# A change to a kernel

A Trainium2 kernel in Tile. Each change is traced through the code before it is run; then its result is given, and at the end why.

## The inputs

From the reference program:

~~~python
D_MODEL = 1024
BATCH = 1
SEQ = 512
DEPTH = 1
MIX_WIDTH = D_MODEL
ATTN_WIDTH = D_MODEL // 2
CONV_WIDTH = MIX_WIDTH - ATTN_WIDTH
HEAD_DIM = 64
N_HEADS = ATTN_WIDTH // HEAD_DIM
ROT_DIM = HEAD_DIM // 4
ROPE_THETA = 500000.0
MOBA_BLOCK = 256
MOBA_TOP_K = 3
Q_CHUNK = 64
CONV_WIDTH_K = 31
D_FF = 4 * D_MODEL
EPS = 1e-6
IN_COLS = 3 * ATTN_WIDTH + 2 * CONV_WIDTH
kernel_name = "hybrid_moba_conformer_parallel_heads"
_drawn_inputs = setup_inputs
def setup_inputs(seed: int = 0) -> dict:
    key = jax.random.key(seed)
    ks = jax.random.split(key, 16)
    f32 = jnp.float32
    L = DEPTH
    nrm = lambda k, shape, fan: jax.random.normal(k, shape, f32) * fan ** -0.5
    return {
        "x": jax.random.normal(ks[0], (BATCH, SEQ, D_MODEL), f32),
        "g_mix_norm": 1.0 + 0.02 * jax.random.normal(ks[1], (L, D_MODEL), f32),
        "w_in": nrm(ks[2], (L, D_MODEL, IN_COLS), D_MODEL),
        "b_glu": 0.02 * jax.random.normal(ks[3], (L, 2 * CONV_WIDTH), f32),
        "w_dw": nrm(ks[4], (L, CONV_WIDTH_K, 1, CONV_WIDTH), CONV_WIDTH_K),
        "b_dw": 0.02 * jax.random.normal(ks[5], (L, CONV_WIDTH), f32),
        "g_conv_ln": 1.0 + 0.02 * jax.random.normal(ks[6], (L, CONV_WIDTH), f32),
        "b_conv_ln": 0.02 * jax.random.normal(ks[7], (L, CONV_WIDTH), f32),
        "w_out": nrm(ks[8], (L, MIX_WIDTH, D_MODEL), MIX_WIDTH),
        "g_mlp_norm": 1.0 + 0.02 * jax.random.normal(ks[9], (L, D_MODEL), f32),
        "w_mlp_in": nrm(ks[10], (L, D_MODEL, D_FF), D_MODEL),
        "w_mlp_out": nrm(ks[11], (L, D_FF, D_MODEL), D_FF),
        "g_final": 1.0 + 0.02 * jax.random.normal(ks[12], (D_MODEL,), f32),
    }
def setup_inputs(seed=0):
    import zlib
    import numpy as np
    out = dict(_drawn_inputs(seed))
    spreads = {}
    factors = {'g_mix_norm': 5.251,
     'b_glu': 17.136,
     'b_dw': 13.095,
     'g_conv_ln': 58.118,
     'b_conv_ln': 22.66,
     'g_mlp_norm': 10.697,
     'g_final': 23.416}
    for name, (base, spread) in spreads.items():
        noise = np.random.default_rng([zlib.crc32(name.encode()), seed]).standard_normal(out[name].shape)
        drawn = base * np.exp(spread * noise) if base else spread * noise
        out[name] = __import__('jax').numpy.asarray(drawn.astype(out[name].dtype))
    for name, factor in factors.items():
        out[name] = (out[name] * factor).astype(out[name].dtype)
    return out
~~~

## The kernel

This version passes the check below. Lines that stand in the diff are not repeated here, as marked.

~~~python
# ... lines 1 to 3 stand in the diff
import concourse.tile as tile
from concourse import mybir
# ... lines 6 to 12 stand in the diff
P = 128
D = 1024
S = 512
NT = S // P
KD = D // P
AW = 512
CW = 512
NH = 8
HD = 64
HALF = 8
DFF = 4096
# ... lines 24 to 31 stand in the diff
C_BLN = 16
# ... lines 33 to 201 stand in the diff
    nc.gpsimd.memset(maskf, 0.0)
    nc.gpsimd.affine_select(maskf, maskf, pattern=[[-1, P]], base=0, channel_multiplier=1,
# ... lines 204 to 261 stand in the diff
            nc.tensor.transpose(cp[:, i * P:(i + 1) * P], accs[i][:, ts], ident)
        st = perm.tile([P, 6], F32, tag="bn", name=f"bn{t}", bufs=2)
# ... lines 264 to 362 stand in the diff
    return np.cos(ang).astype(np.float32), np.sin(ang).astype(np.float32)
def kernel(x, g_mix_norm, w_in, b_glu, w_dw, b_dw, g_conv_ln, b_conv_ln, w_out, g_mlp_norm, w_mlp_in,
           w_mlp_out, g_final):
    import concourse.bacc as bacc
    from concourse.bass_utils import run_bass_kernel_spmd
    def arr(a):
        return np.ascontiguousarray(np.asarray(a))
    pack = np.empty((P, C_END), np.float32)
    pack[:, C_BG:C_BG + 8] = arr(b_glu).reshape(8, P).T
    pack[:, C_BDW:C_BDW + 4] = arr(b_dw).reshape(4, P).T
    pack[:, C_GLN:C_GLN + 4] = arr(g_conv_ln).reshape(4, P).T
    pack[:, C_BLN:C_BLN + 4] = arr(b_conv_ln).reshape(4, P).T
# ... lines 375 to 384 stand in the diff
        "g_mlp": arr(g_mlp_norm).reshape(1, D),
        "w1": arr(w_mlp_in).reshape(D, DFF),
        "w2": arr(w_mlp_out).reshape(DFF, D),
        "g_fin": arr(g_final).reshape(1, D),
    }
    nc = bacc.Bacc("TRN2", target_bir_lowering=False, num_devices=1)
    args = [nc.dram_tensor(n, a.shape, F32, kind="ExternalInput").ap() for n, a in arrays.items()]
    args.append(nc.dram_tensor("out", (S, D), F32, kind="ExternalOutput").ap())
    with tile.TileContext(nc) as tc:
        hybrid_layer(tc, *args)
    r = run_bass_kernel_spmd(nc, [arrays], core_ids=[0])
    return r.results[0]["out"].reshape(1, S, D)
~~~

## The check

Each version is built for the chip and then run in the instruction-level simulator with its race detector on. The run must end, and the outputs must be finite and agree with the reference within bounds. A version can fail by a data race, a semaphore race, a deadlock, NaN or inf, wrong values, a read of memory that it has not written, or a refusal by the build. The simulator fills memory that was never written with NaN and refuses most reads of bytes that still belong to an earlier tile. Tile gives a tile its slot at its first write; tiles of one tag take their slots in the order in which the code first writes them, while other ready work may be reordered; a deadlock over slots is found when the kernel is built.

## Change 1, to the kernel above

~~~diff
--- before.py
+++ after.py
@@ -1,3 +1,4 @@
+from collections import deque
 from contextlib import ExitStack
 import numpy as np
 import concourse.bass as bass
@@ -6,7 +7,6 @@
 from concourse._compat import with_exitstack
 F32 = mybir.dt.float32
 FR = mybir.dt.float32r
-BF = mybir.dt.bfloat16
 AF = mybir.ActivationFunctionType
 OP = mybir.AluOpType
 AX = mybir.AxisListType
@@ -24,8 +24,9 @@
 TAPS = 31
 EPS = 1e-6
 MASKED = -(2.0 ** 127)
-POOL_BLOCKS = (0,)
+POOL_BLOCKS = (0, 2)
 CHUNK = 8
+LAG = 2
 C_BG = 0
 C_BDW = 8
 C_GLN = 12
@@ -33,169 +34,100 @@
 C_WDW = 20
 C_COS = C_WDW + 4 * TAPS
 C_SIN = C_COS + NT * HALF
-C_END = C_SIN + NT * HALF
+C_G = C_SIN + NT * HALF
+C_END = C_G + KD
 @with_exitstack
-def hybrid_layer(ctx: ExitStack, tc: tile.TileContext, x, g_mix, pack, w_in, w_out, g_mlp, w1, w2, g_fin, out):
+def hybrid_layer(ctx: ExitStack, tc: tile.TileContext, x, pack, w_in, w_out, g_mlp, w1, w2, g_fin, out):
     nc = tc.nc
     perm = ctx.enter_context(tc.tile_pool(name="perm", bufs=1))
-    psum = ctx.enter_context(tc.tile_pool(name="psum", bufs=8, space=bass.MemoryType.PSUM))
+    psum = ctx.enter_context(tc.tile_pool(name="psum", bufs=4, space=bass.MemoryType.PSUM))
+    ctx.enter_context(tc.manual_schedule())
+    def acc(name):
+        return psum.tile([P, 512], F32, tag="acc", name=name)
     def bank(name):
         return psum.tile([P, 512], F32, tag="ps", name=name)
     def f32(ap):
         return ap.bitcast(F32)
+    def stat(name):
+        return perm.tile([P, 1], F32, tag="st", name=name, bufs=32)
+    def colblock(w, c):
+        return w[:, c * P:(c + 1) * P].rearrange("(a p) b -> p a b", p=P)
+    def rowpair(w, k, c0):
+        return w[k * P:(k + 2) * P, c0:c0 + 512].rearrange("(a p) b -> p a b", p=P)
+    srcs = []
+    for i in range(4):
+        srcs += [colblock(w_in, 16 + i), colblock(w_in, 12 + i)]
+    for w in range(3):
+        srcs += [rowpair(w_in, k, w * AW) for k in range(0, KD, 2)]
+    for k0 in (0, 4):
+        for hf in range(2):
+            srcs += [rowpair(w_out, k, hf * 512) for k in (k0, k0 + 2)]
+    for c in range(DFF // P // CHUNK):
+        srcs += [colblock(w1, c * CHUNK + b) for b in range(CHUNK)]
+        for hf in range(2):
+            srcs += [rowpair(w2, c * CHUNK + k, hf * 512) for k in range(0, CHUNK, 2)]
+    raws, parts = {}, {}
+    RAW, SPL = 4, 3
+    def load_unit():
+        n = len(raws)
+        if n < len(srcs):
+            raw = perm.tile([P, 1024], F32, tag="raw", name=f"raw{n}", bufs=RAW)
+            nc.sync.dma_start(raw.rearrange("p (a b) -> p a b", a=srcs[n].shape[1]), srcs[n])
+            raws[n] = raw
+    def split_unit(hi_eng=None):
+        n = len(parts)
+        if n < len(srcs):
+            hi = perm.tile([P, 1024], FR, tag="wh", name=f"wh{n}", bufs=SPL)
+            lo = perm.tile([P, 1024], FR, tag="wl", name=f"wl{n}", bufs=SPL)
+            if hi_eng is nc.vector:
+                nc.vector.tensor_copy(hi, raws[n])
+            else:
+                nc.scalar.copy(hi, raws[n])
+            nc.vector.tensor_sub(lo, raws[n], f32(hi))
+            a = srcs[n].shape[1]
+            parts[n] = (hi.rearrange("p (a b) -> p a b", a=a), lo.rearrange("p (a b) -> p a b", a=a))
+            load_unit()
+    nunit = [0]
+    def unit(ahead=2):
+        n = nunit[0]
+        nunit[0] += 1
+        while len(parts) < min(n + 1 + ahead, len(srcs)):
+            split_unit()
+        return parts[n]
+    bgq = {"dve": deque(), "pool": deque()}
+    credit = {"dve": 0.0, "pool": 0.0}
+    share = {"dve": 0.55, "pool": 0.8}
+    def background(us):
+        for e, q in bgq.items():
+            credit[e] += us * share[e]
+            while q and credit[e] >= q[0][0]:
+                cost, fn = q.popleft()
+                credit[e] -= cost
+                fn()
+            if not q:
+                credit[e] = min(credit[e], 0.0)
+    def mm3(ps, sh, sl, mh, ml, first, last):
+        nc.tensor.matmul(ps, sh, mh, start=first, stop=False)
+        nc.tensor.matmul(ps, sh, ml, start=False, stop=False)
+        nc.tensor.matmul(ps, sl, mh, start=False, stop=last)
+        background(3 * mh.shape[-1] / 2400)
+    xt = [perm.tile([P, D], F32, tag="x", name=f"x{t}", bufs=NT) for t in range(NT)]
+    pk = perm.tile([P, C_END], F32, name="pk")
+    for t in range(2):
+        nc.sync.dma_start(xt[t], x[t * P:(t + 1) * P, :])
+    nc.sync.dma_start(pk, pack)
+    load_unit()
+    load_unit()
+    for t in range(2, NT):
+        nc.sync.dma_start(xt[t], x[t * P:(t + 1) * P, :])
+    load_unit()
+    load_unit()
+    mhalf = perm.tile([P, 1], F32, name="mhalf")
+    nc.gpsimd.memset(mhalf, -0.5)
     ident = perm.tile([P, P], F32, name="ident")
     nc.gpsimd.memset(ident, 1.0)
     nc.gpsimd.affine_select(ident, ident, pattern=[[-1, P]], base=0, channel_multiplier=1,
                             compare_op=OP.is_equal, fill=0.0)
-    ones = perm.tile([1, P], F32, name="ones")
-    nc.vector.memset(ones, 1.0)
-    mhalf = perm.tile([P, 1], F32, name="mhalf")
-    nc.vector.memset(mhalf, -0.5)
-    grow = perm.tile([1, D], F32, name="grow")
-    nc.scalar.dma_start(grow, g_mix)
-    pk = perm.tile([P, C_END], F32, name="pk")
-    xt = [perm.tile([P, D], F32, tag="x", name=f"x{t}", bufs=NT) for t in range(NT)]
-    for t in range(NT):
-        nc.sync.dma_start(xt[t], x[t * P:(t + 1) * P, :])
-    gbc = perm.tile([P, D], F32, tag="gbc", name="gmixbc", bufs=1)
-    for s in range(2):
-        gp = bank(f"gp{s}")
-        nc.tensor.matmul(gp, ones, grow[:, s * 512:(s + 1) * 512], start=True, stop=True)
-        nc.scalar.copy(gbc[:, s * 512:(s + 1) * 512], gp)
-    def rsqrt_mean(ssq, n, name, pool):
-        ms = pool.tile([P, 1], F32, tag="st", name=f"ms_{name}", bufs=24)
-        nc.vector.tensor_scalar(ms, ssq, 1.0 / n, EPS, op0=OP.mult, op1=OP.add)
-        r = pool.tile([P, 1], F32, tag="st", name=f"r_{name}", bufs=24)
-        nc.gpsimd.tensor_tensor(r, ms, mhalf, op=OP.pow)
-        return r
-    def stat(name):
-        return perm.tile([P, 1], F32, tag="st", name=name, bufs=24)
-    def load_unit(src, name, eng=None):
-        raw = perm.tile([P, 1024], F32, tag="raw", name=f"raw_{name}", bufs=4)
-        a, b = src.shape[1], src.shape[2]
-        (eng or nc.sync).dma_start(raw.rearrange("p (a b) -> p a b", a=a), src)
-        return raw
-    def split(raw, hi, lo):
-        nc.scalar.copy(hi, raw)
-        nc.vector.tensor_sub(lo, raw, f32(hi))
-    def unit(src, name, eng=None):
-        raw = load_unit(src, name, eng)
-        hi = perm.tile([P, 1024], FR, tag="wh", name=f"wh_{name}", bufs=3)
-        lo = perm.tile([P, 1024], FR, tag="wl", name=f"wl_{name}", bufs=3)
-        split(raw, hi, lo)
-        a = src.shape[1]
-        return (hi.rearrange("p (a b) -> p a b", a=a), lo.rearrange("p (a b) -> p a b", a=a))
-    def colblock(w, c):
-        return w[:, c * P:(c + 1) * P].rearrange("(a p) b -> p a b", p=P)
-    def rowpair(w, k, c0):
-        return w[k * P:(k + 2) * P, c0:c0 + 512].rearrange("(a p) b -> p a b", p=P)
-    def mm3(ps, sh, sl, mh, ml, first, last):
-        nc.tensor.matmul(ps, sh, mh, start=first, stop=False)
-        nc.tensor.matmul(ps, sh, ml, start=False, stop=False)
-        nc.tensor.matmul(ps, sl, mh, start=False, stop=last)
-    def transposed_split(src, hiT, loT, t, name):
-        for b in range(2):
-            tp = bank(f"tp_{name}_{b}")
-            for j in range(4):
-                c = 4 * b + j
-                nc.tensor.transpose(tp[:, j * P:(j + 1) * P], src[:, c * P:(c + 1) * P], ident)
-            h = hiT[:, 4 * b:4 * b + 4, t * P:(t + 1) * P]
-            l = loT[:, 4 * b:4 * b + 4, t * P:(t + 1) * P]
-            tv = tp.rearrange("p (a b) -> p a b", a=4)
-            nc.scalar.copy(h, tv)
-            nc.vector.tensor_sub(l, tv, f32(h))
-    phA = ExitStack()
-    pa = phA.enter_context(tc.tile_pool(name="pa", bufs=1))
-    xh = perm.tile([P, KD, S], FR, tag="xh", name="xh")
-    xl = perm.tile([P, KD, S], FR, tag="xl", name="xl")
-    for t in range(NT):
-        junk = perm.tile([P, D], BF, tag="junk", name=f"junk{t}")
-        ssq = stat(f"ssq{t}")
-        nc.scalar.activation(junk, xt[t], AF.Square, accum_out=ssq)
-        r = rsqrt_mean(ssq, D, f"n1{t}", perm)
-        xn = pa.tile([P, D], F32, tag="ptah", name=f"xn{t}", bufs=2)
-        nc.vector.scalar_tensor_tensor(xn, xt[t], r, gbc, op0=OP.mult, op1=OP.mult)
-        transposed_split(xn, xh, xl, t, f"x{t}")
-    nc.scalar.dma_start(pk, pack)
-    hins, accs = [], []
-    for i in range(4):
-        zs = []
-        for s in (1, 0):
-            c = 3 * AW // P + s * 4 + i
-            wh, wl = unit(colblock(w_in, c), f"u{i}{s}")
-            ps = bank(f"u{i}{s}")
-            for k in range(KD):
-                mm3(ps, wh[:, k], wl[:, k], xh[:, k], xl[:, k], k == 0, k == KD - 1)
-            zs.append(ps)
-        sg = pa.tile([P, S], F32, tag="sg", name=f"sg{i}", bufs=2)
-        nc.scalar.activation(sg, zs[0], AF.Sigmoid, bias=pk[:, C_BG + 4 + i:C_BG + 5 + i])
-        hin = pa.tile([P, TAPS - 1 + S], F32, tag="hin", name=f"hin{i}", bufs=4)
-        nc.vector.memset(hin[:, 0:TAPS - 1], 0.0)
-        nc.vector.scalar_tensor_tensor(hin[:, TAPS - 1:], zs[1], pk[:, C_BG + i:C_BG + i + 1], sg,
-                                       op0=OP.add, op1=OP.mult)
-        hins.append(hin)
-    def wtap(i, j):
-        c = C_WDW + i * TAPS + j
-        return pk[:, c:c + 1]
-    def conv(i):
-        acc = pa.tile([P, S], F32, tag="acc", name=f"acc{i}", bufs=4)
-        hin = hins[i]
-        if i in POOL_BLOCKS:
-            nc.gpsimd.tensor_scalar(acc, hin[:, 0:S], wtap(i, 0), pk[:, C_BDW + i:C_BDW + i + 1],
-                                    op0=OP.mult, op1=OP.add)
-            for j in range(1, TAPS):
-                tmp = pa.tile([P, S], F32, tag="ctmp", name=f"ct{i}_{j}", bufs=1)
-                nc.gpsimd.tensor_scalar(tmp, hin[:, j:j + S], wtap(i, j), 1.0, op0=OP.mult, op1=OP.mult)
-                nc.gpsimd.tensor_tensor(acc, acc, tmp, op=OP.add)
-        else:
-            nc.vector.tensor_scalar(acc, hin[:, 0:S], wtap(i, 0), pk[:, C_BDW + i:C_BDW + i + 1],
-                                    op0=OP.mult, op1=OP.add)
-            for j in range(1, TAPS):
-                nc.vector.scalar_tensor_tensor(acc, hin[:, j:j + S], wtap(i, j), acc, op0=OP.mult, op1=OP.add)
-        accs.append(acc)
-    qTh = pa.tile([P, 4, S], FR, name="qTh")
-    qTl = pa.tile([P, 4, S], FR, name="qTl")
-    kTh = pa.tile([P, 4, S], FR, name="kTh")
-    kTl = pa.tile([P, 4, S], FR, name="kTl")
-    vh = pa.tile([P, NT, AW], FR, name="vh")
-    vl = pa.tile([P, NT, AW], FR, name="vl")
-    for w, nm in ((0, "q"), (1, "k"), (2, "v")):
-        banks = [bank(f"{nm}{t}") for t in range(NT)]
-        for kp in range(0, KD, 2):
-            wh, wl = unit(rowpair(w_in, kp, w * AW), f"{nm}{kp}")
-            for kk in range(2):
-                k = kp + kk
-                for t in range(NT):
-                    ts = slice(t * P, (t + 1) * P)
-                    mm3(banks[t], xh[:, k, ts], xl[:, k, ts], wh[:, kk], wl[:, kk], k == 0, k == KD - 1)
-        for t in range(NT):
-            if nm == "v":
-                nc.scalar.copy(vh[:, t], banks[t])
-                nc.vector.tensor_sub(vl[:, t], banks[t], f32(vh[:, t]))
-                continue
-            qf = pa.tile([P, AW], F32, tag="qf", name=f"{nm}f{t}", bufs=2)
-            nc.scalar.activation(qf, banks[t], AF.Copy, scale=HD ** -0.5 if nm == "q" else 1.0)
-            qv = qf.rearrange("p (h d) -> p h d", h=NH)
-            cos = pk[:, C_COS + t * HALF:C_COS + (t + 1) * HALF].unsqueeze(1).to_broadcast([P, NH, HALF])
-            sin = pk[:, C_SIN + t * HALF:C_SIN + (t + 1) * HALF].unsqueeze(1).to_broadcast([P, NH, HALF])
-            rt = pa.tile([P, 4, NH, HALF], F32, tag="rope", name=f"rp{nm}{t}", bufs=2)
-            x1, x2 = qv[:, :, 0:HALF], qv[:, :, HALF:2 * HALF]
-            nc.gpsimd.tensor_tensor(rt[:, 0], x1, cos, op=OP.mult)
-            nc.gpsimd.tensor_tensor(rt[:, 1], x2, sin, op=OP.mult)
-            nc.gpsimd.tensor_tensor(rt[:, 2], x2, cos, op=OP.mult)
-            nc.gpsimd.tensor_tensor(rt[:, 3], x1, sin, op=OP.mult)
-            nc.gpsimd.tensor_tensor(x1, rt[:, 0], rt[:, 1], op=OP.subtract)
-            nc.gpsimd.tensor_tensor(x2, rt[:, 2], rt[:, 3], op=OP.add)
-            tp = bank(f"tp{nm}{t}")
-            for p in range(4):
-                nc.tensor.transpose(tp[:, p * P:(p + 1) * P], qf[:, p * P:(p + 1) * P], ident)
-            h, l = (qTh, qTl) if nm == "q" else (kTh, kTl)
-            tv = tp.rearrange("p (a b) -> p a b", a=4)
-            hs, ls = h[:, :, t * P:(t + 1) * P], l[:, :, t * P:(t + 1) * P]
-            nc.scalar.copy(hs, tv)
-            nc.vector.tensor_sub(ls, tv, f32(hs))
-    for i in range(4):
-        conv(i)
     identr = perm.tile([P, P], FR, name="identr")
     nc.vector.tensor_copy(identr, ident)
     maskf = perm.tile([P, P], F32, name="maskf")
@@ -204,58 +136,231 @@
                             compare_op=OP.is_ge, fill=MASKED)
     maskr = perm.tile([P, P], FR, name="maskr")
     nc.vector.tensor_copy(maskr, maskf)
-    mixh = perm.tile([P, KD, S], FR, tag="xh", name="mixh")
-    mixl = perm.tile([P, KD, S], FR, tag="xl", name="mixl")
-    for p in range(4):
-        for hh in range(2):
-            r0 = hh * HD
-            rows = slice(r0, r0 + HD)
-            pAh = pa.tile([P, 2, S], FR, tag="ptah", name=f"pah{p}{hh}", bufs=2)
-            pAl = pa.tile([P, 2, S], FR, tag="ptal", name=f"pal{p}{hh}", bufs=2)
-            pBh = pa.tile([P, 2, S // 2], FR, tag="ptbh", name=f"pbh{p}{hh}", bufs=2)
-            pBl = pa.tile([P, 2, S // 2], FR, tag="ptbl", name=f"pbl{p}{hh}", bufs=2)
-            for qt in range(NT):
-                n = (qt + 1) * P
-                qs = slice(qt * P, (qt + 1) * P)
-                sp = bank(f"s{p}{hh}{qt}")
-                qh, ql = qTh[rows, p, qs], qTl[rows, p, qs]
-                kh, kl = kTh[rows, p, 0:n], kTl[rows, p, 0:n]
-                nc.tensor.matmul(sp[:, 0:n], qh, kh, start=True, stop=False)
-                nc.tensor.matmul(sp[:, 0:n], qh, kl, start=False, stop=False)
-                nc.tensor.matmul(sp[:, 0:n], ql, kh, start=False, stop=False)
-                nc.tensor.matmul(sp[:, qs], identr, maskr, start=False, stop=True)
-                nm = stat(f"nm{p}{hh}{qt}")
-                nc.vector.tensor_reduce(nm, sp[:, 0:n], AX.X, OP.max, negate=True)
-                pr = pa.tile([P, S], F32, tag="pr", name=f"pr{p}{hh}{qt}", bufs=2)
-                sm = stat(f"sm{p}{hh}{qt}")
-                nc.scalar.activation(pr[:, 0:n], sp[:, 0:n], AF.Exp, bias=nm, accum_out=sm)
-                rs = stat(f"rs{p}{hh}{qt}")
-                nc.vector.reciprocal(rs, sm)
-                nc.gpsimd.tensor_scalar(pr[:, 0:n], pr[:, 0:n], rs, 1.0, op0=OP.mult, op1=OP.mult)
-                tp = bank(f"pt{p}{hh}{qt}")
-                for j in range(qt + 1):
-                    nc.tensor.transpose(tp[:, j * P:(j + 1) * P], pr[:, j * P:(j + 1) * P], ident)
-                tv = tp.rearrange("p (a b) -> p a b", a=4)
-                na = min(qt + 1, 2)
-                nc.scalar.copy(pAh[:, 0:na, qs], tv[:, 0:na])
-                nc.vector.tensor_sub(pAl[:, 0:na, qs], tv[:, 0:na], f32(pAh[:, 0:na, qs]))
-                if qt >= 2:
-                    bs = slice((qt - 2) * P, (qt - 1) * P)
-                    nc.scalar.copy(pBh[:, 0:qt - 1, bs], tv[:, 2:qt + 1])
-                    nc.vector.tensor_sub(pBl[:, 0:qt - 1, bs], tv[:, 2:qt + 1], f32(pBh[:, 0:qt - 1, bs]))
-            op = bank(f"o{p}{hh}")
-            cs = slice(p * P, (p + 1) * P)
-            for j in range(NT):
-                q0 = j * P
-                if j < 2:
-                    mh, ml = pAh[:, j, q0:], pAl[:, j, q0:]
-                else:
-                    mh, ml = pBh[:, j - 2, q0 - S // 2:], pBl[:, j - 2, q0 - S // 2:]
-                mm3(op[:, q0:], vh[:, j, cs], vl[:, j, cs], mh, ml, j == 0, j == NT - 1)
-            nc.scalar.copy(mixh[rows, p], op[rows])
-            nc.vector.tensor_sub(mixl[rows, p], op[rows], f32(mixh[rows, p]))
-    cbanks = [bank(f"cb{i}") for i in range(4)]
-    for t in range(NT):
+    def rsqrt_of(ssq, scale, add, name):
+        ms = stat(f"ms_{name}")
+        nc.gpsimd.tensor_scalar(ms, ssq, scale, add, op0=OP.mult, op1=OP.add)
+        r = stat(f"r_{name}")
+        nc.gpsimd.tensor_tensor(r, ms, mhalf, op=OP.pow)
+        return r
+    phA = ExitStack()
+    pa = phA.enter_context(tc.tile_pool(name="pa", bufs=1))
+    xh = perm.tile([P, KD, S], FR, tag="xh", name="xh")
+    xl = perm.tile([P, KD, S], FR, tag="xl", name="xl")
+    def norm1(t):
+        xn = pa.tile([P, D], F32, tag="ptah", name=f"xn{t}", bufs=2)
+        ssq = stat(f"ssq{t}")
+        nc.scalar.activation(xn, xt[t], AF.Square, accum_out=ssq)
+        r = rsqrt_of(ssq, 1.0 / D, EPS, f"n1{t}")
+        nc.vector.tensor_scalar(xn, xt[t], r, None, op0=OP.mult)
+        return xn
+    def transpose_half(xns, hf):
+        banks = [acc(f"tx{hf}{b}") for b in range(4)]
+        for s in range(2):
+            for c in range(KD):
+                nc.tensor.transpose(banks[c // 2][:, (c % 2) * 256 + s * P:(c % 2) * 256 + (s + 1) * P],
+                                    xns[s][:, c * P:(c + 1) * P], ident)
+        for c in range(KD):
+            tp = banks[c // 2][:, (c % 2) * 256:(c % 2 + 1) * 256]
+            g = pk[:, C_G + c:C_G + c + 1]
+            h, l = xh[:, c, hf * 256:(hf + 1) * 256], xl[:, c, hf * 256:(hf + 1) * 256]
+            nc.scalar.activation(h, tp, AF.Copy, scale=g)
+            nc.vector.scalar_tensor_tensor(l, tp, g, f32(h), op0=OP.mult, op1=OP.subtract)
+    def block(ps, w, mh, ml, cols=slice(0, S)):
+        for k in range(KD):
+            mm3(ps[:, cols], w[0][:, k], w[1][:, k], mh[:, k, cols], ml[:, k, cols], k == 0, k == KD - 1)
+    H0, H1 = slice(0, S // 2), slice(S // 2, S)
+    xns = [norm1(0), norm1(1)]
+    split_unit()
+    transpose_half(xns, 0)
+    split_unit()
+    xns = [norm1(2), norm1(3)]
+    hins, accs = {}, {}
+    def wtap(i, j):
+        c = C_WDW + i * TAPS + j
+        return pk[:, c:c + 1]
+    def conv_dve(i, j):
+        if j == 0:
+            nc.vector.tensor_scalar(accs[i], hins[i][:, 0:S], wtap(i, 0), pk[:, C_BDW + i:C_BDW + i + 1],
+                                    op0=OP.mult, op1=OP.add)
+        else:
+            nc.vector.scalar_tensor_tensor(accs[i], hins[i][:, j:j + S], wtap(i, j), accs[i],
+                                           op0=OP.mult, op1=OP.add)
+    def conv_pool(i, j):
+        if j == 0:
+            nc.gpsimd.tensor_scalar(accs[i], hins[i][:, 0:S], wtap(i, 0), pk[:, C_BDW + i:C_BDW + i + 1],
+                                    op0=OP.mult, op1=OP.add)
+        else:
+            tmp = pa.tile([P, S], F32, tag="ctmp", name=f"ct{i}_{j}", bufs=2)
+            nc.scalar.activation(tmp, hins[i][:, j:j + S], AF.Copy, scale=wtap(i, j))
+            nc.gpsimd.tensor_tensor(accs[i], accs[i], tmp, op=OP.add)
+    def glu(i, zg, za):
+        sg = pa.tile([P, S], F32, tag="sg", name=f"sg{i}", bufs=1)
+        nc.scalar.activation(sg, zg, AF.Sigmoid, bias=pk[:, C_BG + 4 + i:C_BG + 5 + i])
+        hin = pa.tile([P, TAPS - 1 + S], F32, tag="hin", name=f"hin{i}", bufs=4)
+        nc.gpsimd.memset(hin[:, 0:TAPS - 1], 0.0)
+        nc.vector.scalar_tensor_tensor(hin[:, TAPS - 1:], za, pk[:, C_BG + i:C_BG + i + 1], sg,
+                                       op0=OP.add, op1=OP.mult)
+        hins[i] = hin
+        accs[i] = pa.tile([P, S], F32, tag="acc", name=f"acc{i}", bufs=4)
+        e, fn, cost = ("pool", conv_pool, 1.3) if i in POOL_BLOCKS else ("dve", conv_dve, 0.67)
+        for j in range(TAPS):
+            bgq[e].append((cost, lambda i=i, j=j: fn(i, j)))
+    z = [bank(f"u{n}") for n in range(3)]
+    w = [unit(0), unit(1)]
+    block(z[0], w[0], xh, xl, H0)
+    block(z[1], w[1], xh, xl, H0)
+    transpose_half(xns, 1)
+    w.append(unit(0))
+    block(z[2], w[2], xh, xl, H0)
+    for n in range(3):
+        block(z[n], w[n], xh, xl, H1)
+        if n == 1:
+            glu(0, z[0], z[1])
+            split_unit()
+    for n in range(3, 8):
+        zn = bank(f"u{n}")
+        block(zn, unit(), xh, xl)
+        z.append(zn)
+        if n % 2:
+            glu(n // 2, z[n - 1], z[n])
+    qTh = pa.tile([P, 4, S], FR, name="qTh")
+    qTl = pa.tile([P, 4, S], FR, name="qTl")
+    kTh = pa.tile([P, 4, S], FR, name="kTh")
+    kTl = pa.tile([P, 4, S], FR, name="kTl")
+    vh = pa.tile([P, NT, AW], FR, name="vh")
+    vl = pa.tile([P, NT, AW], FR, name="vl")
+    def kmajor(banks, mh, ml, k, w, kk, first, last):
+        for t in range(NT):
+            ts = slice(t * P, (t + 1) * P)
+            mm3(banks[t], mh[:, k, ts], ml[:, k, ts], w[0][:, kk], w[1][:, kk], first, last)
+    def rope(nm, t, ps):
+        qf = pa.tile([P, AW], F32, tag="qf", name=f"{nm}f{t}", bufs=2)
+        nc.scalar.activation(qf, ps, AF.Copy, scale=HD ** -0.5 if nm == "q" else 1.0)
+        qv = qf.rearrange("p (h d) -> p h d", h=NH)
+        cos = pk[:, C_COS + t * HALF:C_COS + (t + 1) * HALF].unsqueeze(1).to_broadcast([P, NH, HALF])
+        sin = pk[:, C_SIN + t * HALF:C_SIN + (t + 1) * HALF].unsqueeze(1).to_broadcast([P, NH, HALF])
+        rt = pa.tile([P, 4, NH, HALF], F32, tag="rope", name=f"rp{nm}{t}", bufs=1)
+        x1, x2 = qv[:, :, 0:HALF], qv[:, :, HALF:2 * HALF]
+        nc.vector.tensor_tensor(rt[:, 0], x1, cos, op=OP.mult)
+        nc.vector.tensor_tensor(rt[:, 1], x2, sin, op=OP.mult)
+        nc.vector.tensor_tensor(rt[:, 2], x2, cos, op=OP.mult)
+        nc.vector.tensor_tensor(rt[:, 3], x1, sin, op=OP.mult)
+        nc.vector.tensor_tensor(x1, rt[:, 0], rt[:, 1], op=OP.subtract)
+        nc.vector.tensor_tensor(x2, rt[:, 2], rt[:, 3], op=OP.add)
+        return qf
+    def rope_transpose(nm, t, qf):
+        tp = bank(f"tp{nm}{t}")
+        for p in range(4):
+            nc.tensor.transpose(tp[:, p * P:(p + 1) * P], qf[:, p * P:(p + 1) * P], ident)
+        h, l = (qTh, qTl) if nm == "q" else (kTh, kTl)
+        tv = tp.rearrange("p (a b) -> p a b", a=4)
+        hs, ls = h[:, :, t * P:(t + 1) * P], l[:, :, t * P:(t + 1) * P]
+        nc.scalar.copy(hs, tv)
+        nc.vector.tensor_sub(ls, tv, f32(hs))
+    def project(nm, late):
+        banks = [acc(f"{nm}{t}") for t in range(NT)]
+        for kp in range(0, KD, 2):
+            w = unit()
+            for kk in range(2):
+                kmajor(banks, xh, xl, kp + kk, w, kk, kp + kk == 0, kp + kk == KD - 1)
+                if late:
+                    late.popleft()()
+        return banks
+    def roped(nm, banks):
+        late = deque()
+        first = [rope(nm, 0, banks[0]), rope(nm, 1, banks[1])]
+        def go(t):
+            rope_transpose(nm, t, first[t])
+            if t + 2 < NT:
+                first.append(rope(nm, t + 2, banks[t + 2]))
+        for t in range(NT):
+            late.append(lambda t=t: go(t))
+        return late
+    qb = project("q", deque())
+    kb = project("k", roped("q", qb))
+    late = roped("k", kb)
+    vb = [acc(f"v{t}") for t in range(NT)]
+    fill = deque()
+    def add_fill(ready, banks, mh, ml, k, w, kk, first, last):
+        for t in range(NT):
+            ts = slice(t * P, (t + 1) * P)
+            fill.append((ready, lambda t=t, ts=ts: mm3(banks[t], mh[:, k, ts], ml[:, k, ts], w[0][:, kk], w[1][:, kk],
+                                                       first, last)))
+    for kp in range(0, KD, 2):
+        w = unit() if kp < 4 else None
+        for kk in range(2):
+            k = kp + kk
+            if kp < 4:
+                kmajor(vb, xh, xl, k, w, kk, k == 0, False)
+                late.popleft()()
+    slots = [(h, qt) for h in range(NH) for qt in range(NT)]
+    probs, pT = {}, {}
+    def scores(h, qt):
+        p, r0 = h // 2, (h % 2) * HD
+        rows = slice(r0, r0 + HD)
+        n = (qt + 1) * P
+        qs = slice(qt * P, (qt + 1) * P)
+        sp = bank(f"s{h}{qt}")
+        qh, ql = qTh[rows, p, qs], qTl[rows, p, qs]
+        kh, kl = kTh[rows, p, 0:n], kTl[rows, p, 0:n]
+        nc.tensor.matmul(sp[:, 0:n], qh, kh, start=True, stop=False)
+        nc.tensor.matmul(sp[:, 0:n], qh, kl, start=False, stop=False)
+        nc.tensor.matmul(sp[:, 0:n], ql, kh, start=False, stop=False)
+        nc.tensor.matmul(sp[:, qs], identr, maskr, start=False, stop=True)
+        background(n * 3 / 2400)
+        nm = stat(f"nm{h}{qt}")
+        nc.vector.tensor_reduce(nm, sp[:, 0:n], AX.X, OP.max, negate=True)
+        return sp, nm
+    def softmax(h, qt, sp, nm):
+        n = (qt + 1) * P
+        pr = pa.tile([P, S], F32, tag="pr", name=f"pr{h}{qt}", bufs=LAG + 1)
+        sm = stat(f"sm{h}{qt}")
+        nc.scalar.activation(pr[:, 0:n], sp[:, 0:n], AF.Exp, bias=nm, accum_out=sm)
+        rs = stat(f"rs{h}{qt}")
+        nc.vector.reciprocal(rs, sm)
+        nc.gpsimd.tensor_scalar(pr[:, 0:n], pr[:, 0:n], rs, 1.0, op0=OP.mult, op1=OP.mult)
+        probs[h, qt] = pr
+    def prob_transpose(h, qt):
+        if qt == 0:
+            pT[h] = [pa.tile([P, 2, S], FR, tag="ptah", name=f"pah{h}", bufs=2),
+                     pa.tile([P, 2, S], FR, tag="ptal", name=f"pal{h}", bufs=2),
+                     pa.tile([P, 2, S // 2], FR, tag="ptbh", name=f"pbh{h}", bufs=2),
+                     pa.tile([P, 2, S // 2], FR, tag="ptbl", name=f"pbl{h}", bufs=2)]
+        pr = probs.pop((h, qt))
+        tp = bank(f"pt{h}{qt}")
+        for j in range(qt + 1):
+            nc.tensor.transpose(tp[:, j * P:(j + 1) * P], pr[:, j * P:(j + 1) * P], ident)
+        background((qt + 1) * 0.107)
+        return tp
+    def prob_split(h, qt, tp):
+        pAh, pAl, pBh, pBl = pT[h]
+        qs = slice(qt * P, (qt + 1) * P)
+        tv = tp.rearrange("p (a b) -> p a b", a=4)
+        na = min(qt + 1, 2)
+        nc.scalar.copy(pAh[:, 0:na, qs], tv[:, 0:na])
+        nc.vector.tensor_sub(pAl[:, 0:na, qs], tv[:, 0:na], f32(pAh[:, 0:na, qs]))
+        if qt >= 2:
+            bs = slice((qt - 2) * P, (qt - 1) * P)
+            nc.scalar.copy(pBh[:, 0:qt - 1, bs], tv[:, 2:qt + 1])
+            nc.vector.tensor_sub(pBl[:, 0:qt - 1, bs], tv[:, 2:qt + 1], f32(pBh[:, 0:qt - 1, bs]))
+    mix = {}
+    def values(h):
+        p, r0 = h // 2, (h % 2) * HD
+        rows = slice(r0, r0 + HD)
+        pAh, pAl, pBh, pBl = pT.pop(h)
+        op = bank(f"o{h}")
+        cs = slice(p * P, (p + 1) * P)
+        for j in range(NT):
+            q0 = j * P
+            if j < 2:
+                mh, ml = pAh[:, j, q0:], pAl[:, j, q0:]
+            else:
+                mh, ml = pBh[:, j - 2, q0 - S // 2:], pBl[:, j - 2, q0 - S // 2:]
+            mm3(op[:, q0:], vh[:, j, cs], vl[:, j, cs], mh, ml, j == 0, j == NT - 1)
+        nc.scalar.copy(mix["h"][rows, p], op[rows])
+        nc.vector.tensor_sub(mix["l"][rows, p], op[rows], f32(mix["h"][rows, p]))
+    ys = {}
+    def ln_stats(t):
         ts = slice(t * P, (t + 1) * P)
         cp = bank(f"cp{t}")
         for i in range(4):
@@ -264,99 +369,193 @@
         nc.vector.bn_stats(st, cp)
         mv = perm.tile([P, 2], F32, tag="mv", name=f"mv{t}", bufs=2)
         nc.vector.bn_aggr(mv, st)
-        r = rsqrt_mean(mv[:, 1:2], 1.0, f"ln{t}", perm)
-        y = pa.tile([P, CW], F32, tag="hin", name=f"y{t}", bufs=4)
-        nc.vector.tensor_scalar(y, cp, mv[:, 0:1], r, op0=OP.subtract, op1=OP.mult)
-        for i in range(4):
-            nc.tensor.transpose(cbanks[i][:, ts], y[:, i * P:(i + 1) * P], ident)
-    for i in range(4):
-        sw = pa.tile([P, S], F32, tag="sg", name=f"sw{i}", bufs=2)
+        r = rsqrt_of(mv[:, 1:2], 1.0, EPS, f"ln{t}")
+        ys[t] = pa.tile([P, CW], F32, tag="hin", name=f"y{t}", bufs=4)
+        nc.vector.tensor_scalar(ys[t], cp, mv[:, 0:1], r, op0=OP.subtract, op1=OP.mult)
+    y0, y1 = [], []
+    units_v = [unit(0), unit(1)]
+    for n in range(2):
+        for kk in range(2):
+            k = 4 + 2 * n + kk
+            add_fill(0, vb, xh, xl, k, units_v[n], kk, False, k == KD - 1)
+    wo = {}
+    nslots = len(slots)
+    live = {}
+    for i in range(nslots + 4):
+        if i == 4:
+            share["dve"], share["pool"] = 0.3, 0.6
+        if i < nslots:
+            live[i] = scores(*slots[i])
+        tp = prob_transpose(*slots[i - LAG]) if LAG <= i < nslots + LAG else None
+        if i < nslots:
+            softmax(*slots[i], *live.pop(i))
+        if tp is not None:
+            prob_split(*slots[i - LAG], tp)
+        n = 2 if i < 8 else 1
+        while n and fill and fill[0][0] <= i:
+            fill.popleft()[1]()
+            n -= 1
+        if i == 7:
+            while fill:
+                fill.popleft()[1]()
+            for t in range(NT):
+                nc.scalar.copy(vh[:, t], vb[t])
+                nc.vector.tensor_sub(vl[:, t], vb[t], f32(vh[:, t]))
+            mix["h"] = perm.tile([P, KD, S], FR, tag="xh", name="mixh")
+            mix["l"] = perm.tile([P, KD, S], FR, tag="xl", name="mixl")
+            y0 = [acc(f"y0{t}") for t in range(NT)]
+        if i >= 7 and (i - 7) % 4 == 0:
+            h = (i - 7) // 4
+            values(h)
+            if h == 1:
+                wo[0] = unit(1)
+            if h == 5:
+                wo[2] = unit(1)
+            if h % 2 and h < 6:
+                add_fill(i + 2, y0, mix["h"], mix["l"], h // 2, wo[h // 2 // 2 * 2], h // 2 % 2, h == 1, False)
+        if i == 20:
+            while bgq["dve"] or bgq["pool"]:
+                share["dve"] = share["pool"] = 1.0
+                background(1.0)
+        if i in (22, 24, 26, 28):
+            ln_stats((i - 22) // 2)
+    while fill:
+        fill.popleft()[1]()
+    cbanks = {}
+    def ln_back(i):
+        cbanks[i] = bank(f"cb{i}")
+        for t in range(NT):
+            nc.tensor.transpose(cbanks[i][:, t * P:(t + 1) * P], ys[t][:, i * P:(i + 1) * P], ident)
+    def swish(i):
+        sw = pa.tile([P, S], F32, tag="sg", name=f"sw{i}", bufs=1)
         nc.scalar.activation(sw, cbanks[i], AF.Silu, bias=pk[:, C_BLN + i:C_BLN + i + 1],
                              scale=pk[:, C_GLN + i:C_GLN + i + 1])
-        nc.scalar.copy(mixh[:, 4 + i], sw)
-        nc.vector.tensor_sub(mixl[:, 4 + i], sw, f32(mixh[:, 4 + i]))
+        nc.vector.tensor_copy(mix["h"][:, 4 + i], sw)
+        nc.vector.tensor_sub(mix["l"][:, 4 + i], sw, f32(mix["h"][:, 4 + i]))
+    def omm(ps, k, t, w, kk, first, last):
+        ts = slice(t * P, (t + 1) * P)
+        mm3(ps, mix["h"][:, k, ts], mix["l"][:, k, ts], w[0][:, kk], w[1][:, kk], first, last)
+    ln_back(0)
+    ln_back(1)
+    swish(0)
+    swish(1)
+    for t in range(NT):
+        omm(y0[t], 3, t, wo[2], 1, False, False)
+    ln_back(2)
+    ln_back(3)
+    swish(2)
+    swish(3)
+    w = [unit(0), unit(1)]
+    for t in range(NT):
+        ps = bank(f"y1{t}")
+        y1.append(ps)
+        for k in range(4):
+            omm(ps, k, t, w[k // 2], k % 2, k == 0, False)
     phA.close()
     pm = ctx.enter_context(tc.tile_pool(name="pm", bufs=1, reuse_waits="tile"))
     gml = perm.tile([P, D], F32, tag="gbc", name="gmlpbc", bufs=1)
-    nc.sync.dma_start(gml, bass.AP(tensor=g_mlp.tensor, offset=g_mlp.offset, ap=[[0, P], [1, D]]))
-    banks = [bank(f"y0{t}") for t in range(NT)]
-    for kp in range(0, KD, 2):
-        wh, wl = unit(rowpair(w_out, kp, 0), f"wo{kp}")
+    nc.scalar.dma_start(gml, bass.AP(tensor=g_mlp.tensor, offset=g_mlp.offset, ap=[[0, P], [1, D]]))
+    c0 = {}
+    def half_ssq(t, name):
+        hn = pm.tile([P, D], F32, tag="ostage", name=f"{name}{t}", bufs=2)
+        ssq = stat(f"ssq0{name}{t}")
+        nc.scalar.activation(hn[:, 0:512], xt[t][:, 0:512], AF.Square, accum_out=ssq)
+        c0[t] = stat(f"c0{name}{t}")
+        nc.gpsimd.tensor_scalar(c0[t], ssq, 1.0 / D, EPS, op0=OP.mult, op1=OP.add)
+    def norm(t, g, name):
+        hn = pm.tile([P, D], F32, tag="ostage", name=f"{name}n{t}", bufs=2)
+        ssq = stat(f"ssq1{name}{t}")
+        nc.scalar.activation(hn[:, 512:], xt[t][:, 512:], AF.Square, accum_out=ssq)
+        r = rsqrt_of(ssq, 1.0 / D, c0[t], f"{name}{t}")
+        nc.vector.scalar_tensor_tensor(hn, xt[t], r, g, op0=OP.mult, op1=OP.mult)
+        return hn
+    for n in range(2):
+        w = unit(1)
         for kk in range(2):
-            k = kp + kk
             for t in range(NT):
-                ts = slice(t * P, (t + 1) * P)
-                mm3(banks[t], mixh[:, k, ts], mixl[:, k, ts], wh[:, kk], wl[:, kk], k == 0, k == KD - 1)
+                omm(y0[t], 4 + 2 * n + kk, t, w, kk, False, n == 1 and kk == 1)
+    w = [unit(0), unit(1)]
     for t in range(NT):
-        nc.vector.tensor_add(xt[t][:, 0:512], xt[t][:, 0:512], banks[t])
-    ffh = pm.tile([P, CHUNK, 512], FR, tag="ffh", name="woh")
-    ffl = pm.tile([P, CHUNK, 512], FR, tag="ffl", name="wol")
-    for kp in range(0, KD, 2):
-        raw = load_unit(rowpair(w_out, kp, 512), f"wo1{kp}")
-        split(raw.rearrange("p (a b) -> p a b", a=2), ffh[:, kp:kp + 2], ffl[:, kp:kp + 2])
+        nc.vector.tensor_add(xt[t][:, 0:512], xt[t][:, 0:512], y0[t])
+        half_ssq(t, "h")
     hTh = pm.tile([P, KD, S], FR, name="hTh")
     hTl = pm.tile([P, KD, S], FR, name="hTl")
+    def transpose_tile(t, src):
+        for b in range(2):
+            tp = acc(f"th{t}{b}")
+            for j in range(4):
+                c = 4 * b + j
+                nc.tensor.transpose(tp[:, j * P:(j + 1) * P], src[:, c * P:(c + 1) * P], ident)
+            h = hTh[:, 4 * b:4 * b + 4, t * P:(t + 1) * P]
+            l = hTl[:, 4 * b:4 * b + 4, t * P:(t + 1) * P]
+            tv = tp.rearrange("p (a b) -> p a b", a=4)
+            nc.scalar.copy(h, tv)
+            nc.vector.tensor_sub(l, tv, f32(h))
+    hns = []
     for t in range(NT):
-        ts = slice(t * P, (t + 1) * P)
-        ps = bank(f"y1{t}")
-        for k in range(KD):
-            mm3(ps, mixh[:, k, ts], mixl[:, k, ts], ffh[:, k], ffl[:, k], k == 0, k == KD - 1)
-        nc.vector.tensor_add(xt[t][:, 512:], xt[t][:, 512:], ps)
-        junk = perm.tile([P, D], BF, tag="junk", name=f"junkm{t}")
-        ssq = stat(f"ssqm{t}")
-        nc.scalar.activation(junk, xt[t], AF.Square, accum_out=ssq)
-        r = rsqrt_mean(ssq, D, f"n2{t}", perm)
-        hn = pm.tile([P, D], F32, tag="ostage", name=f"hn{t}", bufs=2)
-        nc.vector.scalar_tensor_tensor(hn, xt[t], r, gml, op0=OP.mult, op1=OP.mult)
-        transposed_split(hn, hTh, hTl, t, f"h{t}")
-    gfi = perm.tile([P, D], F32, tag="gbc", name="gfinbc", bufs=1)
-    nc.sync.dma_start(gfi, bass.AP(tensor=g_fin.tensor, offset=g_fin.offset, ap=[[0, P], [1, D]]))
+        for k in range(4, KD):
+            omm(y1[t], k, t, w[(k - 4) // 2], k % 2, False, k == KD - 1)
+        nc.vector.tensor_add(xt[t][:, 512:], xt[t][:, 512:], y1[t])
+        if t >= 2:
+            transpose_tile(t - 2, hns[t - 2])
+        hns.append(norm(t, gml, "h"))
     NCH = DFF // P // CHUNK
+    ff = {}
+    def relu_square(c, b, ps):
+        rl = pm.tile([P, S], F32, tag="rl", name=f"rl{c}_{b}", bufs=2)
+        nc.scalar.activation(rl, ps, AF.Relu)
+        sq = pm.tile([P, S], F32, tag="sq", name=f"sq{c}_{b}", bufs=2)
+        nc.vector.tensor_mul(sq, rl, rl)
+        nc.scalar.copy(ff["h"][:, b], sq)
+        nc.vector.tensor_sub(ff["l"][:, b], sq, f32(ff["h"][:, b]))
+    gfi = None
     for c in range(NCH):
-        ffh = pm.tile([P, CHUNK, S], FR, tag="ffh", name=f"ffh{c}")
-        ffl = pm.tile([P, CHUNK, S], FR, tag="ffl", name=f"ffl{c}")
-        for b in range(CHUNK):
-            wh, wl = unit(colblock(w1, c * CHUNK + b), f"w1{c}_{b}")
+        ff["h"] = pm.tile([P, CHUNK, S], FR, tag="ffh", name=f"ffh{c}")
+        ff["l"] = pm.tile([P, CHUNK, S], FR, tag="ffl", name=f"ffl{c}")
+        b0 = 0
+        if c == 0:
+            w = [unit(0), unit(1)]
+            z = [bank("ff0_0"), bank("ff0_1")]
+            block(z[0], w[0], hTh, hTl, H0)
+            transpose_tile(2, hns[2])
+            block(z[1], w[1], hTh, hTl, H0)
+            transpose_tile(3, hns[3])
+            for n in range(2):
+                block(z[n], w[n], hTh, hTl, H1)
+                relu_square(c, n, z[n])
+            b0 = 2
+            gfi = perm.tile([P, D], F32, tag="gbc", name="gfinbc", bufs=1)
+            nc.scalar.dma_start(gfi, bass.AP(tensor=g_fin.tensor, offset=g_fin.offset, ap=[[0, P], [1, D]]))
+        for b in range(b0, CHUNK):
             ps = bank(f"ff{c}_{b}")
-            for k in range(KD):
-                mm3(ps, wh[:, k], wl[:, k], hTh[:, k], hTl[:, k], k == 0, k == KD - 1)
-            rl = pm.tile([P, S], F32, tag="rl", name=f"rl{c}_{b}", bufs=2)
-            nc.scalar.activation(rl, ps, AF.Relu)
-            sq = pm.tile([P, S], F32, tag="sq", name=f"sq{c}_{b}", bufs=2)
-            nc.vector.tensor_mul(sq, rl, rl)
-            nc.scalar.copy(ffh[:, b], sq)
-            nc.vector.tensor_sub(ffl[:, b], sq, f32(ffh[:, b]))
-        lastc = c == NCH - 1
+            block(ps, unit(), hTh, hTl)
+            relu_square(c, b, ps)
+        def zmm(ps, k, t, w, first, last):
+            ts = slice(t * P, (t + 1) * P)
+            mm3(ps, ff["h"][:, k, ts], ff["l"][:, k, ts], w[0][:, k % 2], w[1][:, k % 2], first, last)
         for hf in range(2):
             cols = slice(hf * 512, (hf + 1) * 512)
-            banks = [bank(f"z{c}{hf}{t}") for t in range(NT)]
-            tail = CHUNK - 4 if (lastc and hf == 1) else CHUNK
-            units = []
-            for kp in range(0, CHUNK, 2):
-                wh, wl = unit(rowpair(w2, c * CHUNK + kp, hf * 512), f"w2{c}{hf}{kp}")
-                if kp >= tail:
-                    units.append((kp, wh, wl))
-                    continue
-                for kk in range(2):
-                    k = kp + kk
+            banks = [acc(f"z{c}{hf}{t}") for t in range(NT)]
+            final = c == NCH - 1 and hf == 1
+            tail = CHUNK - 4 if final else CHUNK
+            for kp in range(0, tail, 2):
+                w = unit()
+                for k in (kp, kp + 1):
                     for t in range(NT):
-                        ts = slice(t * P, (t + 1) * P)
-                        mm3(banks[t], ffh[:, k, ts], ffl[:, k, ts], wh[:, kk], wl[:, kk], k == 0, k == CHUNK - 1)
+                        zmm(banks[t], k, t, w, k == 0, k == CHUNK - 1)
+            if not final:
+                for t in range(NT):
+                    nc.vector.tensor_add(xt[t][:, cols], xt[t][:, cols], banks[t])
+                    if c == NCH - 1:
+                        half_ssq(t, "f")
+                continue
+            w = [unit(0), unit(1)]
             for t in range(NT):
-                ts = slice(t * P, (t + 1) * P)
-                for kp, wh, wl in units:
-                    for kk in range(2):
-                        k = kp + kk
-                        mm3(banks[t], ffh[:, k, ts], ffl[:, k, ts], wh[:, kk], wl[:, kk], False, k == CHUNK - 1)
+                for k in range(tail, CHUNK):
+                    zmm(banks[t], k, t, w[(k - tail) // 2], False, k == CHUNK - 1)
                 nc.vector.tensor_add(xt[t][:, cols], xt[t][:, cols], banks[t])
-                if lastc and hf == 1:
-                    junk = perm.tile([P, D], BF, tag="junk", name=f"junkf{t}")
-                    ssq = stat(f"ssqf{t}")
-                    nc.scalar.activation(junk, xt[t], AF.Square, accum_out=ssq)
-                    r = rsqrt_mean(ssq, D, f"n3{t}", perm)
-                    ot = pm.tile([P, D], F32, tag="ostage", name=f"ot{t}", bufs=2)
-                    nc.vector.scalar_tensor_tensor(ot, xt[t], r, gfi, op0=OP.mult, op1=OP.mult)
-                    nc.sync.dma_start(out[t * P:(t + 1) * P, :], ot)
+                ot = norm(t, gfi, "f")
+                nc.sync.dma_start(out[t * P:(t + 1) * P, :], ot)
 def _rope_tables():
     inv = np.float32(500000.0) ** (-np.arange(HALF, dtype=np.float32) * np.float32(2.0) / np.float32(2 * HALF))
     ang = np.arange(S, dtype=np.float32)[:, None] * inv.astype(np.float32)[None, :]
@@ -375,10 +574,10 @@
     pack[:, C_WDW:C_COS] = arr(w_dw).reshape(TAPS, 4, P).transpose(2, 1, 0).reshape(P, 4 * TAPS)
     cos, sin = _rope_tables()
     pack[:, C_COS:C_SIN] = cos.reshape(NT, P, HALF).transpose(1, 0, 2).reshape(P, NT * HALF)
-    pack[:, C_SIN:C_END] = sin.reshape(NT, P, HALF).transpose(1, 0, 2).reshape(P, NT * HALF)
+    pack[:, C_SIN:C_G] = sin.reshape(NT, P, HALF).transpose(1, 0, 2).reshape(P, NT * HALF)
+    pack[:, C_G:C_END] = arr(g_mix_norm).reshape(KD, P).T
     arrays = {
         "x": arr(x).reshape(S, D),
-        "g_mix": arr(g_mix_norm).reshape(1, D),
         "pack": pack,
         "w_in": arr(w_in).reshape(D, -1),
         "w_out": arr(w_out).reshape(D, D),
~~~

### Trace

1. The diff, hunk by hunk.
 - Imports: `deque` is added and `BF` dropped, together with the `junk` tiles that used it.
 - Constants: `POOL_BLOCKS = (0, 2)`, `LAG = 2`, and `C_G` with 8 more columns of `pk`.
 - Front: `psum` goes to `bufs=4` with tags `acc` and `ps`. `tc.manual_schedule()` is entered. Weights come from the ordered list `srcs` through `raw` (4), `wh` and `wl` (3). `bgq` interleaves the convolution with `mm3`.
 - Norm and GLU: `transpose_half` applies the gain, and `block` works on H0 and H1.
 - Projections: `project` and `roped` overlap one projection's rope with the next projection's matmuls. They use `acc`, `qf` (2), `rope` (1) and `ps`.
 - Attention: a lag-2 pipeline, with `fill` for the rest of v and for y0. LN statistics are interleaved.
 - Output projection and MLP: `half_ssq`, `norm`, `transpose_tile` and split units.
 - Host: `g_mix` moves into `pack`.

2. Host columns. `C_COS` = 20+124 = 144, `C_SIN` = 176, `C_G` = 208, `C_END` = 216. `pack[:, C_G:C_END]` is P by 8, and `reshape(KD, P).T` gives channel c*128+p at [p, c]. `g = pk[:, C_G + c:...]` matches the transposed layout. `args` follows the order of `arrays`, and `g_mix` leaves both the signature and the dictionary. This closes.

3. Space. `perm`: x, raw, xh and xl are 65536 bytes; wh and wl 24576; pk 864; the four 128-wide tiles 2048; gbc 4096; small tiles about 1200. That is about 98300.
 `pa`: ptah and ptal 16384; ptbh and ptbl 8192; ctmp 4096; sg 2048; hin about 8704; acc 8192; q/k/v splits 49152; qf 4096; rope 1024; pr 6144. That is 108032.
 Together they take about 206300, against about 208 KiB usable, which the Trainium skill's SBUF page gives. `pm` is smaller, at 81920. PSUM is 4 + 4 banks of 2 KiB, exactly 8. Space closes.

4. Weight order and slots. `unit(n)` with `ahead=2` splits n+2 and evicts n-1.
 - First trips: 0, 1 and 2 are split. `split_unit()` inside `n == 1` writes 3 over 0, whose H1 block is already emitted. `unit()` for 3 then splits 4 and 5 over 1 and 2, both used.
 - Middle: `wo[0]` is unit 20 and `wo[2]` is unit 21, the hf 0 pairs k=0 and k=2. Units 22 and 23 are hf 1, 24 and 25 hf 0 k=4 and 6, 26 and 27 hf 1. This matches `srcs`. Splitting 23 evicts 20, whose k=1 fill was ready at i=21 and was spent by i=24.
 - Later: 28 and 29 go over 25 and 26, both used. `load_unit()` refills a raw slot after both of its readers. This closes.

5. PSUM bits. Does H1's `start` destroy H0 in one bank? The Trainium skill's PSUM page says first_mm clears bits of the bank and not its data. H0's group has ended before H1's begins, so its values stay. The y0 groups have one bank each: k=0 has `h == 1` as first, then k=1, 2, 3, 4 to 7 add. The v groups start at k=0 and end at k=7 through `fill`: 16 entries, two per trip, gone at i=7 before the copies. This closes.

6. `acc` banks through the projections. `qb = project("q", deque())` leaves q0..q3 in the four `acc` slots. `roped("q", qb)` is evaluated before `project("k", ...)`, and emits `rope(nm, 0, banks[0])` and `rope(nm, 1, banks[1])`. These read q0 and q1, so two slots can be released.
 In `project("k")`, the first trip runs `kmajor(...)` over `for t in range(NT)`. The matmuls write k0, k1, k2, k3, and only afterwards comes `late.popleft()()`. k0 and k1 take the slots of q0 and q1. k2 needs the slot of q2 or q3.

7. Who releases q2? Its only reader is `nc.scalar.activation(qf, ps, AF.Copy, ...)` in `rope(nm, 2, banks[2])`. That is emitted by `go(0)`, after the four first writes of k. Can ScalarE run it ahead of TensorE? Its output is a `qf` tile with `bufs=2`. qf0 and qf1 hold both slots, and qf0's last readers are the four transposes of `rope_transpose(nm, 0, first[0])`. Those transposes are TensorE instructions, emitted after k2's matmul.
 In emitted order the chain is: k2's matmul waits for the release of q2; q2 waits for rope(2); rope(2) waits for the release of qf0; qf0 waits for TensorE transposes behind k2's matmul. This is a cycle.

8. Can another slot or order break it? The `acc` tag has four slots, and tx0/tx1 are already gone; there is no fifth. `rope_transpose` writes tag `ps`, where a bank is free, so the transposes could be placed ahead of k2 if the scheduler may move ready work on TensorE. The code enters `tc.manual_schedule()`, whose name and whose use beside the hand-credited `background` indicate emitted order per engine. The definition of this mode is not printed, so this stays the uncertain point. With v the pattern repeats: v2 is written in the first `kmajor(vb, ...)`, before `rope("k", 2, ...)` in `late`.

9. Attention slots. `pr` has 3: at trip i, `prob_transpose(i-2)` comes before `softmax(i)` writes, so the release is earlier in order. Head tiles have 2: pT[h+2] opens at 4h+10, after `values(h)` at 4h+7. `mix` takes the tags of xh and xl at i=7, after the fill is drained. `values(0)` follows the vh copies. All close in emitted order.

10. LN and convolution. The queues are drained at i=20, and `ln_stats` at 22 reads `accs`. y0 then takes `hin`, whose readers are all emitted. `sg` with one buffer is read before the next write. POOL adds read `ctmp` written by ScalarE; no GpSimd operand lies in PSUM. This closes.

11. MLP. `half_ssq` writes only columns 0:512 of `hn` and reads none. `norm` writes 512: and then overwrites the whole tile. `c0[t]` is used as a per-partition scalar after its write, and 32 `st` slots hold the live ones. `transpose_tile(t-2)` precedes the `norm(t)` that reuses `ostage`. At c=0 the H0 blocks need only tiles 0 and 1, and tiles 2 and 3 are transposed before H1. This closes.

12. Weighing. The arithmetic, unit order, space and accumulation groups hold. One fault remains: the first matmul into k2 precedes in TensorE's order the transposes that free `qf`, and through it q2's bank. With emitted order kept it is certain and found at the build. With free reordering of ready work it dissolves. The forecast is a slot deadlock, with real doubt about the scheduling mode.

Verdict before the run: it deadlocks (chance of passing: 42 in 100).

### Result

The version deadlocked.

~~~text
DeadlockException: Deadlock detected!
Tile k2_828 (needed by I-846, InstMatmult from kernel.py::110) is waiting for a slot of tag 'acc' of pool 'psum' (bufs=4); all of that tag's slots are held by k0_826, k1_827, q2_633, q3_634.
Tile raw19_910 (needed by I-911, InstDMACopy from kernel.py::75) is waiting for a slot of tag 'raw' of pool 'perm' (bufs=4); all of that tag's slots are held by raw15_683, raw16_726, raw17_769, raw18_834.
If the tiles on a line above must be live at the same time, raise bufs= for their tag or give some of them another tag.
  line 592, in kernel: with tile.TileContext(nc) as tc:
~~~

## Trying a fix

Steps 6 and 7 already found this fault. `k2_828` is the k2 write of step 6, held out of tag `acc` by `k0_826`, `k1_827`, `q2_633` and `q3_634`. `raw19_910` likely waits only because splits behind that stop keep `raw15_683` to `raw18_834`. Step 8's v repeat is mended too.

~~~diff
--- before.py
+++ after.py
@@ -230,6 +230,8 @@
     vh = pa.tile([P, NT, AW], FR, name="vh")
     vl = pa.tile([P, NT, AW], FR, name="vl")
-    def kmajor(banks, mh, ml, k, w, kk, first, last):
+    def kmajor(banks, mh, ml, k, w, kk, first, last, late=()):
         for t in range(NT):
+            if first and late and t >= 2:
+                late.popleft()()
             ts = slice(t * P, (t + 1) * P)
             mm3(banks[t], mh[:, k, ts], ml[:, k, ts], w[0][:, kk], w[1][:, kk], first, last)
@@ -263,5 +265,5 @@
             w = unit()
             for kk in range(2):
-                kmajor(banks, xh, xl, kp + kk, w, kk, kp + kk == 0, kp + kk == KD - 1)
+                kmajor(banks, xh, xl, kp + kk, w, kk, kp + kk == 0, kp + kk == KD - 1, late)
                 if late:
                     late.popleft()()
@@ -292,6 +294,7 @@
             k = kp + kk
             if kp < 4:
-                kmajor(vb, xh, xl, k, w, kk, k == 0, False)
-                late.popleft()()
+                kmajor(vb, xh, xl, k, w, kk, k == 0, False, late)
+                if late:
+                    late.popleft()()
     slots = [(h, qt) for h in range(NH) for qt in range(NT)]
     probs, pT = {}, {}
~~~

Now `go(0)` precedes k2 and `go(1)` precedes k3: each frees a `qf` slot by its transposes and then reads the q bank that the next matmul takes. The v projection gets the same order, and its later pop is guarded because two of the four entries go early. No buffer is added, so space is unchanged. A later slot cycle or a wrong value that the build never reached remains the risk; attention and the MLP close in emitted order, so passing is favoured. Chance of passing: 82 in 100.

The patched version passed the check.

The run confirms the cause for k: with two closures emitted inside the first `kmajor`, the slot cycle is gone, and the patched version, not run on a chip, passes. It cures the fault for the check and adds no buffer. With four `acc` slots, k2 and k3 have to wait for the ScalarE copies of q2 and q3 in either version; the patch emits those copies, and the transposes that free their `qf` slots, ahead of the two first writes. The same hunks mend v, but no run tested v alone, so that need is not proven.

## Why change 1 failed

A tile that takes over a slot waits for the last reader of the old tile. Where emitted order is kept, none of what that reader waits for may stand behind the new tile's first write on the same engine. The waiting tile and holders in the message, and the code, bear this out.

Before the change, the rope loop of one projection was emitted whole ahead of the next one's matmuls, and one `ps` tag had eight slots.

On a chip. The build stops while the instructions are being ordered, so no program exists and nothing reaches a chip.

The trace in hindsight. The forecast of a slot deadlock was right, and steps 6 and 7 decided it. Step 8 rested on a guess, because the definition of `tc.manual_schedule()` is not printed. The result settles that the transposes were not moved ahead of k2's matmul. The repeat at v2 follows from the same code, but the failing version was stopped at k2, and the patched version mends both places at once. The trace did not foresee the `raw19_910` line, which is likely a consequence: raw15 is split at the next `unit()`, behind the stalled matmuls.

To carry over. When a change emits readers of the tiles in a full tag after the first writes of the next tiles under `tc.manual_schedule()`, follow each held slot's last reader through its own output tag, and check that no link waits on an instruction that stands behind the new first write on that write's engine.
